# A change to a kernel

A Trainium2 kernel in Tile. Each change is traced through the code before it is run; then its result is given, and at the end why.

## The inputs

From the reference program:

~~~python
D_MODEL = 1024
BATCH = 1
SEQ = 256
DEPTH = 2
HEAD_DIM = 64
BLOCK = 128
A_GROUPS = ((128, 1), (512, 4), (2048, 16))
A_HEADS = 12
A_W = A_HEADS * HEAD_DIM
B_Q_HEADS = 16
B_KV_HEADS = 2
B_WINDOW = 128
B_QW = B_Q_HEADS * HEAD_DIM
B_KVW = B_KV_HEADS * HEAD_DIM
C_HEADS = 8
C_KEY_DIM = 64
C_VAL_DIM = 128
C_CHUNK = 128
C_QK = C_HEADS * C_KEY_DIM
C_V = C_HEADS * C_VAL_DIM
N_BRANCH = 3
D_FF = 2816
ROPE_THETA = 10000.0
LN_EPS = 1e-5
ALPHA = (2.0 * DEPTH) ** 0.25
BETA = (8.0 * DEPTH) ** -0.25
IN_SPLITS = (A_W, A_W, A_W, A_W, A_W, A_W, A_W, A_W, A_W, B_QW, B_KVW, B_KVW, C_QK, C_QK, C_V, C_V, N_BRANCH * D_MODEL)
V_COLS = (2, 5, 8, 11, 14)
IN_COLS = sum(IN_SPLITS)
kernel_name = 'hybrid_dilated_swa_retention_macaron_deepnorm'
_drawn_inputs = setup_inputs
def setup_inputs(seed: int = 0) -> dict:
    key = jax.random.key(seed)
    ks = jax.random.split(key, 20)
    f32 = jnp.float32
    def nrm(k, shape, scale):
        return jax.random.normal(k, shape, f32) * scale
    x = jax.random.normal(ks[0], (BATCH, SEQ, D_MODEL), f32)
    offsets = jax.random.randint(ks[1], (BATCH, 1), 0, 4096, dtype=jnp.int32)
    positions = (jnp.arange(SEQ, dtype=jnp.int32)[None, :] + offsets).astype(jnp.int32)
    col_scale = jnp.concatenate([jnp.full((n,), BETA if i in V_COLS else 1.0, f32) for i, n in enumerate(IN_SPLITS)])
    w_in = nrm(ks[2], (DEPTH, D_MODEL, IN_COLS), D_MODEL ** -0.5) * col_scale
    gate_bias = nrm(ks[3], (DEPTH, N_BRANCH * D_MODEL), 0.02)
    attn_sinks = nrm(ks[4], (DEPTH, B_Q_HEADS), 0.5)
    w_proj_a = nrm(ks[5], (DEPTH, A_W, D_MODEL), BETA * A_W ** -0.5)
    w_proj_b = nrm(ks[6], (DEPTH, B_QW, D_MODEL), BETA * B_QW ** -0.5)
    w_proj_c = nrm(ks[7], (DEPTH, C_V, D_MODEL), BETA * C_V ** -0.5)
    w_out = nrm(ks[8], (DEPTH, D_MODEL, D_MODEL), BETA * D_MODEL ** -0.5)
    ffn1_up = nrm(ks[9], (DEPTH, D_MODEL, 2 * D_FF), D_MODEL ** -0.5)
    ffn1_down = nrm(ks[10], (DEPTH, D_FF, D_MODEL), BETA * D_FF ** -0.5)
    ffn2_up = nrm(ks[11], (DEPTH, D_MODEL, 2 * D_FF), D_MODEL ** -0.5)
    ffn2_down = nrm(ks[12], (DEPTH, D_FF, D_MODEL), BETA * D_FF ** -0.5)
    ln1_g = 1.0 + nrm(ks[13], (DEPTH, D_MODEL), 0.02)
    ln1_b = nrm(ks[14], (DEPTH, D_MODEL), 0.02)
    ln2_g = 1.0 + nrm(ks[15], (DEPTH, D_MODEL), 0.02)
    ln2_b = nrm(ks[16], (DEPTH, D_MODEL), 0.02)
    ln3_g = 1.0 + nrm(ks[17], (DEPTH, D_MODEL), 0.02)
    ln3_b = nrm(ks[18], (DEPTH, D_MODEL), 0.02)
    return {'x': x, 'positions': positions, 'w_in': w_in, 'gate_bias': gate_bias, 'attn_sinks': attn_sinks,
            'w_proj_a': w_proj_a, 'w_proj_b': w_proj_b, 'w_proj_c': w_proj_c, 'w_out': w_out,
            'ffn1_up': ffn1_up, 'ffn1_down': ffn1_down, 'ffn2_up': ffn2_up, 'ffn2_down': ffn2_down,
            'ln1_g': ln1_g, 'ln1_b': ln1_b, 'ln2_g': ln2_g, 'ln2_b': ln2_b, 'ln3_g': ln3_g, 'ln3_b': ln3_b}
def setup_inputs(seed=0):
    import zlib
    import numpy as np
    out = dict(_drawn_inputs(seed))
    spreads = {}
    factors = {'gate_bias': 64.0, 'attn_sinks': 25.19, 'w_proj_a': 4.295, 'w_proj_b': 4.003}
    for name, (base, spread) in spreads.items():
        noise = np.random.default_rng([zlib.crc32(name.encode()), seed]).standard_normal(out[name].shape)
        drawn = base * np.exp(spread * noise) if base else spread * noise
        out[name] = __import__('jax').numpy.asarray(drawn.astype(out[name].dtype))
    for name, factor in factors.items():
        out[name] = (out[name] * factor).astype(out[name].dtype)
    return out
~~~

## The kernel

This version passes the check below. Parts that the changes do not touch are left out, as marked.

~~~python
import math
from collections import deque
from contextlib import ExitStack
import numpy as np
import concourse.bass as bass
import concourse.tile as tile
from concourse import mybir
F32 = mybir.dt.float32
F32R = mybir.dt.float32r
BF16 = mybir.dt.bfloat16
I32 = mybir.dt.int32
AF = mybir.ActivationFunctionType
OP = mybir.AluOpType
PS = bass.MemoryType.PSUM
S, D, DEPTH, DFF = 256, 1024, 2, 2816
NA, HB, HC = 12, 16, 8
ALPHA = float(np.float32((2.0 * DEPTH) ** 0.25))
EPS = float(np.float32(1e-5))
NEG = -1e30
AW = 768
OFF_QB = 9 * AW
OFF_KB = OFF_QB + 1024
OFF_CQ = OFF_KB + 256
OFF_CK = OFF_CQ + 512
OFF_CV = OFF_CK + 512
OFF_CG = OFF_CV + 1024
OFF_G = OFF_CG + 1024
NEAR_ORDER = np.concatenate([np.arange(r, 128, 4) for r in range(4)])
HEAD_ORDER = np.array([16 * (n // 32) + n % 16 + 32 * (n % 32 // 16) for n in range(64)])
SWAP = [i ^ 16 for i in range(32)]
def up_cols(j):
    return np.concatenate([np.arange(256 * j, 256 * j + 256), DFF + np.arange(256 * j, 256 * j + 256)])
def a_cols(part, s):
    return part * AW + 256 * s + np.arange(256)
def roped(cols):
    return cols.reshape(-1, 64)[:, HEAD_ORDER].reshape(-1)
def mixer_chunks():
    out = []
    for n in range(2):
        out.append(("cv", n, OFF_CV + 512 * n + np.arange(512)))
    out.append(("cq", 0, roped(OFF_CQ + np.arange(512))))
    out.append(("ck", 0, roped(OFF_CK + np.arange(512))))
    for n in range(2):
        out.append(("bq", n, roped(OFF_QB + 512 * n + np.arange(512))))
    aqk = lambda s, g: out.append(("aqk", (s, g), np.concatenate([roped(a_cols(3 * g, s)), roped(a_cols(3 * g + 1, s))])))
    out.append(("bkv", 0, np.concatenate([roped(OFF_KB + np.arange(128)), OFF_KB + 128 + np.arange(128), a_cols(2, 0)])))
    for n in range(2):
        out.append(("cg", n, OFF_CG + 512 * n + np.arange(512)))
    for s in range(3):
        for g in range(3):
            aqk(s, g)
        if s == 1:
            out.append(("av0", 0, np.concatenate([a_cols(2, 1), a_cols(2, 2)])))
        out.append(("avf", s, np.concatenate([a_cols(5, s), a_cols(8, s)])))
    return out
def k_groups(kt):
    r = kt % 4
    return ([(0, r)] if r else []) + [(k, 4) for k in range(r, kt, 4)]
def plan():
    out = []
    std = lambda n: 512 * n + np.arange(512)
    def ffn(w):
        for j in range(11):
            out.append((w + "_up", "up", j, up_cols(j), 8))
        for n in range(2):
            out.append((w + "_down", "down", n, std(n), 22))
    ffn("ffn1")
    for kind, arg, cols in mixer_chunks():
        out.append(("w_in", kind, arg, cols, 8))
    gate = lambda b, n: out.append(("w_in", "gate", (b, n), OFF_G + 1024 * b + std(n), 8))
    proj = lambda b, n, w, kt: out.append((w, "proj", (b, n), std(n), kt))
    for n in range(2):
        proj(1, n, "w_proj_b", 8)
    for n in range(2):
        gate(1, n)
    for b, w, kt in ((2, "w_proj_c", 8), (0, "w_proj_a", 6)):
        for n in range(2):
            gate(b, n)
            proj(b, n, w, kt)
    for n in range(2):
# ... lines 81 to 83 left out
def unit_order():
    p = plan()
    units = [(c, k, n) for c, (_, _, _, _, kt) in enumerate(p) for k, n in k_groups(kt)]
    return p, units
def masks():
    i = np.arange(256)
    near = 128 + NEAR_ORDER[:, None] - i
    far = np.arange(128)[:, None] % 64 - i[:64]
    d = i[128:, None] - i
    ok = [(near >= 0) & (near <= 128), far >= 0, (far >= 0) & (far % 4 == 0), (d >= 0) & (d <= 127)]
    return np.ascontiguousarray(np.where(np.concatenate(ok, axis=1), 0.0, NEG).astype(np.float32))
def decay():
    f = np.float32
    h = np.arange(HC, dtype=f)
    lg = np.log1p(-np.exp2(f(-5.0) - h))
    i = np.arange(256, dtype=f)
    rel = i[None, :] - np.arange(128, dtype=f)[:, None]
    t = np.exp(lg[:, None, None] * np.maximum(rel, f(0.0)))
    t = np.where(rel >= 0, t, f(0.0)) * f(0.125)
    return np.ascontiguousarray(t.transpose(1, 0, 2)).astype(f)
class Kernel:
    PREP = 3
    STAGE = 3
    SLABS = 8
    def __init__(self, ctx, tc, a):
        self.tc, self.nc, self.a = tc, tc.nc, a
        self.ctx = ctx
        pool = lambda n, **k: ctx.enter_context(tc.tile_pool(name=n, **k))
        self.per = pool("per", bufs=1)
        self.wst = pool("wst", bufs=self.STAGE)
# ... lines 114 to 116 left out
        self.pt = pool("pt", bufs=1, space=PS)
        self.p1 = pool("p1", bufs=1, space=PS)
        self.tasks, self.fresh = [[], []], []
        self.pairs = []
        self.last = -3
        self.waiting = deque()
        self.now = 0
    def start(self, gen):
        self.fresh.append(gen)
    def queue(self, gen, kind):
        self.waiting.append((self.now + 2, gen, kind))
    def step(self, gens):
        alive = []
        for g in gens:
            try:
                next(g)
                alive.append(g)
            except StopIteration:
                pass
        return alive
    def tick(self, half):
        self.pairs = self.step(self.pairs)
        alive = self.step(self.tasks[half])
        kind = self.waiting and self.waiting[0][0] <= self.now and self.waiting[0][2]
        if kind and {"two": half == 1, "pair": self.now >= self.last + 4, "quad": not self.pairs}[kind]:
            g = self.waiting.popleft()[1]
            next(g)
            (alive if kind == "two" else self.pairs).append(g)
            self.last = self.now
        self.tasks[half] = alive + self.fresh
        self.fresh = []
        self.now += 1
    def busy(self):
        return self.waiting or self.fresh or self.pairs or self.tasks[0] or self.tasks[1]
    def drain(self):
        while self.busy():
            self.tick(0)
            self.tick(1)
    def build_units(self):
        self.chunks, self.units = [], []
        off = 0
        for l in range(DEPTH):
            p, us = unit_order()
            base = len(self.chunks)
            for c, (w, kind, arg, cols, kt) in enumerate(p):
                self.chunks.append(dict(layer=l, gemm=w, kind=kind, arg=arg, kt=kt, left=[0, 0], ps=[None, None],
                                        idx=c))
            for c, k, n in us:
                self.units.append((base + c, k, n, off))
                off += 128 * n * 512
        for c, k, n, _ in self.units:
# ... lines 168 to 172 left out
    def dma_until(self, u):
        while self.dma_next <= min(u, len(self.units) - 1):
            _, _, n, off = self.units[self.dma_next]
            t = self.wst.tile([128, 4, 512], F32, name="ws")
            w = self.a["w"]
            src = bass.AP(tensor=w.tensor, offset=w.offset + off, ap=[[n * 512, 128], [1, n * 512]])
            self.nc.sync.dma_start(t[:, :n].rearrange("p k n -> p (k n)"), src)
            self.staged[self.dma_next] = t
            self.dma_next += 1
    def dma_early(self, v, k):
        _, _, n, off = self.units[v]
        if k == 0:
            self.staged[v] = self.wst.tile([128, 4, 512], F32, name="ws")
            self.ready[v] = tuple(self.whl.tile([128, 4, 512], F32R, name=x) for x in ("wh", "wl"))
            self.dma_next = self.hi_next = self.lo_next = v + 1
        w = self.a["w"]
        self.nc.sync.dma_start(self.staged[v][:, k], bass.AP(tensor=w.tensor, offset=w.offset + off + 512 * k,
                                                             ap=[[n * 512, 128], [1, 512]]))
    def split_early(self, v, ks):
        for k in ks:
            self.split(*(x[:, k] for x in self.ready[v]), self.staged[v][:, k])
        if k == 3:
            self.dma_until(v + self.STAGE)
    def hi_until(self, u):
        while self.hi_next <= min(u, len(self.units) - 1):
            v = self.hi_next
            n = self.units[v][2]
            self.dma_until(v)
            wh = self.whl.tile([128, 4, 512], F32R, name="wh")
            wl = self.whl.tile([128, 4, 512], F32R, name="wl")
            self.ready[v] = (wh, wl)
            self.nc.scalar.activation(wh[:, :n], self.staged[v][:, :n], AF.Copy)
            self.hi_next += 1
    def lo_until(self, u):
        self.hi_until(u)
        while self.lo_next <= min(u, len(self.units) - 1):
            v = self.lo_next
            n = self.units[v][2]
            ws = self.staged.pop(v)
            wh, wl = self.ready[v]
            self.nc.vector.tensor_tensor(wl[:, :n], ws[:, :n], wh[:, :n].bitcast(F32), op=OP.subtract)
            self.lo_next += 1
            self.dma_until(v + self.STAGE)
    def mm_unit(self, u, t, mid=None, tick=False):
        nc = self.nc
        c, k0, n, _ = self.units[u]
        ch = self.chunks[c]
        if ch["ps"][t] is None:
            ch["ps"][t] = self.acc.tile([128, 512], F32, name="acc")
        ps = ch["ps"][t]
        wh, wl = self.ready[u]
        if k0 == 0 and t == 0:
            if ch["kind"] == "avf" and ch["arg"] == 2:
                assert self.b_done == 4
                self.queue_yT(1, 8)
            elif ch["kind"] == "gate" and ch["arg"] == (2, 0):
                self.queue_yT(2, 8)
            elif ch["kind"] == "gate" and ch["arg"] == (0, 0):
                self.drain()
                self.queue_yT(0, 6)
        ch["left"][t] -= 1
        parts = self.parts(ch, t)
        for i, (c0, c1, f) in enumerate(parts):
            for k in range(n):
                if mid and k == n // 2:
                    mid()
                pairs = f(k0 + k, wh[:, k], wl[:, k])
                for j, (a, b) in enumerate(pairs):
                    first = k0 + k == 0 and i == 0 and j == 0
                    last = ch["left"][t] == 0 and k == n - 1 and j == 2
                    nc.tensor.matmul(ps[:, c0:c1], a, b, start=first, stop=last, skip_group_check=len(parts) > 1)
        if tick:
            self.tick(t)
        if ch["left"][t] == 0:
            getattr(self, "done_" + ch["kind"])(ch, t, ps)
            ch["ps"][t] = None
    def parts(self, ch, t):
        kind = ch["kind"]
        def pairs(k):
            if kind == "down":
                return self.hT[0][:, k], self.hT[1][:, k]
            if kind in ("proj", "out"):
                hi, lo = (self.mT if kind == "out" else self.yT[ch["arg"][0]])[k // 4]
                return hi[:, k % 4], lo[:, k % 4]
            return self.xT[0][:, k], self.xT[1][:, k]
        def tokens(i, order, c0=0, c1=512):
            def f(k, wh, wl):
                h, l = (order(v, i) for v in pairs(k))
                return (l, wh[:, c0:c1]), (h, wl[:, c0:c1]), (h, wh[:, c0:c1])
            return f
        def channels(b):
            def f(k, wh, wl):
                h, l = pairs(k)
                c = slice(128 * b, 128 * b + 128)
                return (wl[:, c], h), (wh[:, c], l), (wh[:, c], h)
            return f
        nat = lambda v, i: v[:, 128 * i:128 * i + 128]
        if kind in ("cq", "ck", "bq", "aqk", "gate", "proj") or kind == "up" and ch["arg"] > 1 or kind == "bkv" and t == 0:
# ... lines 271 to 274 left out
    def setup(self):
        nc, a = self.nc, self.a
        self.x = [self.per.tile([128, 1024], F32, name=f"x{t}") for t in range(2)]
        self.ident = self.per.tile([128, 128], F32, name="ident")
# ... lines 279 to 292 left out
        self.xT = [self.per.tile([128, 8, 256], F32R, name=f"xT{i}") for i in range(2)]
        self.mask = self.per.tile([128, 640], F32, name="mask")
        self.sink = self.per.tile([128, DEPTH, HB], F32, name="sink")
        self.nhalf = self.per.tile([128, 4], F32, name="nhalf")
        nc.vector.memset(self.nhalf, -0.5)
        self.cos = self.per.tile([128, 256], F32, name="cos")
        self.sin = self.per.tile([128, 256], F32, name="sin")
        self.gbias = self.per.tile([128, DEPTH, 3, 8], F32, name="gbias")
        self.st = [self.per.tile([128, 2, 6], F32, name=f"st{t}") for t in range(2)]
    def warm_up(self, n):
        if n == 6:
            self.zero = self.fp.tile([128, 512], BF16, name="zero")
            self.nc.vector.memset(self.zero, 0.0)
            self.warm = self.p1.tile([128, 512], F32, name="S", bufs=2)
        for _ in range(n):
            self.nc.tensor.matmul(self.warm, self.zero[:, :128], self.zero, start=True, stop=True)
    def late_setup(self):
        nc, a, p = self.nc, self.a, self.fp
        sk, ps = a["attn_sinks"], a["pos"]
        pos = p.tile([128, 256], I32, name="pos")
        freq = p.tile([128, 2], F32, name="freq")
# ... lines 314 to 323 left out
        ang = p.tile([128, 256], F32, name="ang")
        n = p.tile([128, 256], F32, name="n")
# ... lines 326 to 341 left out
        nc.scalar.activation(self.sin, ang, AF.Sin, scale=freq[:, 1:2])
# ... lines 343 to 348 left out
    def load_gain(self, queue, which, l, tiles):
        self.g, self.b = tiles
        for t, n in ((self.g, "g"), (self.b, "b")):
            v = self.a[f"ln{which}_{n}"]
            queue.dma_start(t, bass.AP(tensor=v.tensor, offset=v.offset + l * D, ap=[[0, 128], [1, D]]))
    def split(self, hi, lo, ps):
        self.nc.scalar.activation(hi, ps, AF.Copy)
        self.nc.vector.tensor_tensor(lo, ps, hi.bitcast(F32), op=OP.subtract)
    def x_transposes(self, t, js=(0, 1)):
        nc = self.nc
        for j in js:
            pool, tag, n = ((self.pt, "T", 1), (self.p1, "S", 2))[j]
            ps = pool.tile([128, 4, 128], F32, name=tag, bufs=n)
            for k in range(4):
                c = 512 * j + 128 * k
                nc.tensor.transpose(ps[:, k], self.x[t][:, c:c + 128], self.ident)
            sl = lambda v: v[:, 4 * j:4 * j + 4, 128 * t:128 * t + 128]
            self.split(sl(self.xT[0]), sl(self.xT[1]), ps)
    def residual(self, t, n, ps, scale):
        nc = self.nc
        xs = self.x[t][:, 512 * n:512 * n + 512]
        nc.vector.scalar_tensor_tensor(xs, xs, scale, ps, op0=OP.mult, op1=OP.add)
        nc.vector.bn_stats(self.st[t][:, n], xs)
    def norm(self, t, eps):
        nc = self.nc
        mv = self.sml.tile([128, 2], F32, name="mv")
        nc.vector.bn_aggr(mv, self.st[t])
        rs = self.sml.tile([128, 1], F32, name="rs")
        nc.vector.tensor_scalar(rs, mv[:, 1:2], eps, None, op0=OP.add)
        nc.gpsimd.tensor_tensor(rs, rs, self.nhalf[:, 0:1], op=OP.pow)
        for n in range(2):
            sl = slice(512 * n, 512 * n + 512)
            xs = self.x[t][:, sl]
            nc.vector.scalar_tensor_tensor(xs, xs, mv[:, 0:1], self.g[:, sl], op0=OP.subtract, op1=OP.mult)
            nc.vector.scalar_tensor_tensor(xs, xs, rs, self.b[:, sl], op0=OP.mult, op1=OP.add)
    def done_up(self, ch, t, ps):
        nc, j = self.nc, ch["arg"]
        if j > 1:
            if t == 0:
                self.sa = self.fp.tile([128, 512], F32, name="sa", bufs=2)
                nc.scalar.activation(self.sa, ps, AF.Silu)
                return
            h = self.fp.tile([128, 2, 256], F32, name="h", bufs=2)
# ... lines 392 to 394 left out
        sa = self.fp.tile([128, 512], F32, name="sa", bufs=2)[:, :256]
        nc.scalar.activation(sa, ps[:, :256], AF.Silu)
        if t == 0:
            self.h = self.fp.tile([128, 2, 256], F32, name="h", bufs=2)
# ... lines 399 to 401 left out
    def h_transposes(self, j, h):
        nc = self.nc
        ps = self.pt.tile([128, 2, 256], F32, name="T")
        for b in range(2):
            for t in range(2):
                nc.tensor.transpose(ps[:, b, 128 * t:128 * t + 128], h[:, t, 128 * b:128 * b + 128], self.ident)
        self.split(self.hT[0][:, 2 * j:2 * j + 2], self.hT[1][:, 2 * j:2 * j + 2], ps)
        yield
    def done_down(self, ch, t, ps):
        n = ch["arg"]
        self.residual(t, n, ps, 2.0 * ALPHA)
        if n == 1:
            self.norm(t, 4.0 * EPS)
    def rope(self, dst, ps):
        nc = self.nc
        n = ps.shape[1]
        t1, t2 = (self.mp.tile([128, 2, 256], F32, name="rt", bufs=3)[:, :n] for _ in range(2))
        trig = lambda v: v[:, None, :].to_broadcast([128, n, 256])
        nc.vector.stream_shuffle(t2, ps, SWAP)
        nc.vector.tensor_tensor(t1, ps, trig(self.cos), op=OP.mult)
        nc.vector.tensor_tensor(t2, t2, trig(self.sin), op=OP.mult)
        dst(t1, t2)
    def roped(self, half, ps, slab, order="nat"):
        dst = slab[:, 2 * half:2 * half + 2]
        ps = ps.rearrange("p (b t) -> p b t", b=2)
        def add(t1, t2):
            if order == "nat":
                self.nc.vector.tensor_tensor(dst, t1, t2, op=OP.add)
                return
            for b in range(2):
                if order == "quad":
                    v = lambda x: x[:, b].rearrange("p (a c) -> p c a", c=4)
                    d = dst[:, b].rearrange("p (c a) -> p c a", c=4)
                else:
                    v = lambda x: x[:, b].rearrange("p (t a c) -> p t c a", t=2, c=4)
                    d = dst[:, b].rearrange("p (t c a) -> p t c a", t=2, c=4)
                self.nc.vector.tensor_tensor(d, v(t1), v(t2), op=OP.add)
        self.rope(add, ps)
    def new_slab(self):
        return self.mp.tile([128, 4, 256], F32, name="slab", bufs=self.SLABS)
    def new_y(self, form="p (t c) -> p t c", n=2):
        d = dict(zip("bt" if n == 8 else "tc", (n, 2048 // n)))
        return self.mp.tile([128, 2048], F32, name="y", bufs=3).rearrange(form, **d)
    def done_aqk(self, ch, t, ps):
        s, g = ch["arg"]
        if t == 0:
            self.aqk[s, g] = self.new_slab()
        self.roped(t, ps, self.aqk[s, g], "quad" if g else "nat" if t else "near")
    def done_av0(self, ch, t, ps):
        if t == 0:
            self.vn = self.mp.tile([128, 2, 2, 256], F32, name="vn")
        self.nc.scalar.activation(self.vn[:, :, t], ps.rearrange("p (s c) -> p s c", s=2), AF.Copy)
    def done_avf(self, ch, t, ps):
        nc, s = self.nc, ch["arg"]
        if t == 0:
            self.vf[s] = self.mp.tile([128, 4, 256], F32, name="va", bufs=2)
            self.stage = self.new_slab().rearrange("p (t g) c -> p t g c", t=2)
        nc.scalar.activation(self.stage[:, t], ps.rearrange("p (g c) -> p g c", g=2), AF.Copy)
        for r in range(4):
            for g in range(2):
                p0 = 64 * g + 32 * t
                nc.gpsimd.dma_start(self.vf[s][p0:p0 + 32, r], self.stage[r::4, t, g])
        if t == 1:
            self.queue(self.a_quad(s), "quad")
    def done_bkv(self, ch, t, ps):
        nc = self.nc
        if t == 1:
            self.y[0] = self.new_y("p (b t) -> p b t", 8)
            nc.scalar.activation(self.y[0][:, 6:8], ps.rearrange("p (t c) -> p t c", t=2), AF.Copy)
            for n in range(2):
                for b in range(4):
                    self.queue(self.b_pair(n, b), "pair")
            return
        self.kb = self.mp.tile([128, 2, 256], F32, name="kb")
        self.vb = self.mp.tile([128, 2, 128], F32, name="vb")
        def add(t1, t2):
            for n in range(2):
                r = slice(64 * n, 64 * n + 64)
                for e in range(2):
                    nc.vector.tensor_tensor(self.kb[64 * e:64 * e + 64, n], t1[r, 0], t2[r, 0], op=OP.add)
        self.rope(add, ps[:, None, :256])
        vT = self.mp.tile([128, 512], F32, name="rt", bufs=3)
        nc.scalar.activation(vT[:, :256], ps[:, 256:], AF.Copy)
        self.start(self.vb_task(vT))
    def vb_task(self, vT):
        nc = self.nc
        ps = self.pt.tile([128, 2, 128], F32, name="T")
        for t in range(2):
            nc.tensor.transpose(ps[:, t], vT[:, 128 * t:128 * t + 128], self.ident)
        nc.scalar.activation(self.vb, ps, AF.Copy)
        yield
    def probs(self, spare=False):
        p = self.far_probs() if spare else self.mp.tile([128, 768], F32, name="an", bufs=2)
        return p[:, :768].rearrange("p (e k) -> p e k", e=2)
    def far_probs(self):
        return self.mp.tile([128, 1024], F32, name="af")
    def two_S(self):
        return [self.p1.tile([128, 512], F32, name="S", bufs=2) for _ in range(2)]
    def transpose_p(self, P, lo, hi, spare=False):
        nc = self.nc
        ps = self.p1.tile([128, 512], F32, name="S", bufs=2) if spare else self.pt.tile([128, 512], F32, name="T")
        for i in range(lo, hi):
            nc.tensor.transpose(ps[:, 128 * (i - lo):128 * (i - lo) + 128], P[:, 128 * i:128 * i + 128], self.ident)
        nc.scalar.activation(P[:, 128 * lo:128 * hi], ps[:, :128 * (hi - lo)], AF.Copy)
    def pair_scores(self, q, k):
        Sp = self.two_S()
        for t in range(2):
            for e in range(2):
                r = slice(64 * e, 64 * e + 64)
                self.nc.tensor.matmul(Sp[e][:, 128 * t:128 + 256 * t], q[r, 128 * t:128 * t + 128],
                                      k[r, :128 * t + 128], start=True, stop=True)
        return Sp
    def masked(self, P, Sp, mask, mx):
        self.nc.vector.tensor_tensor_reduce(out=P, in0=Sp, in1=mask, op0=OP.add, op1=OP.max, scale=1.0, scalar=-3e38,
                                            accum_out=mx)
    def exp(self, P, nm, den):
        self.nc.scalar.activation(P, P, AF.Exp, bias=nm, scale=0.125, accum_out=den)
    TILES = (slice(0, 128), slice(128, 384))
    def near_scores(self, s, b, stat):
        nc = self.nc
        k = self.aqk[s, 0]
        Sp = self.pair_scores(k[:, b], k[:, 2 + b])
        P = self.probs()
        mx = self.sml.tile([128, 2, 2], F32, name="mx")
        for e in range(2):
            for t in range(2):
                self.masked(P[:, e, self.TILES[t]], Sp[e][:, self.TILES[t]], self.mask[:, 128 - 128 * t:256], mx[:, t, e:e + 1])
        nc.vector.tensor_scalar(stat[:, 0, :, 2 * b:2 * b + 2], mx, -0.125, None, op0=OP.mult)
        for e in range(2):
            h = 2 * b + e
            for t in range(2):
                self.exp(P[:, e, self.TILES[t]], stat[:, 0, t, h:h + 1], stat[:, 1, t, h:h + 1])
        return P
    def far_scores(self, s, stat):
        nc = self.nc
        Sp = self.two_S()
        for b in range(2):
            for rp in range(2):
                for g in range(2):
                    k = self.aqk[s, g + 1]
                    c0 = 256 * b + 128 * rp + 64 * g
                    for e in range(2):
                        for c in range(2):
                            r = slice(64 * e, 64 * e + 64)
                            tq = slice(64 * (2 * rp + c), 64 * (2 * rp + c) + 64)
                            nc.tensor.matmul(Sp[e][64 * c:64 * c + 64, c0:c0 + 64], k[r, b, tq], k[r, 2 + b, tq],
                                             start=True, stop=True)
        P = self.far_probs()
        mx = self.sml.tile([128, 2, 4], F32, name="fx")
        for b in range(2):
            for e in range(2):
                h = 2 * b + e
                for rp in range(2):
                    c0 = 256 * b + 128 * rp
                    self.masked(P[:, 256 * h + 128 * rp:256 * h + 128 * rp + 128], Sp[e][:, c0:c0 + 128],
                                self.mask[:, 256:384], mx[:, rp, h:h + 1])
        nc.vector.tensor_scalar(stat[:, 0], mx, -0.125, None, op0=OP.mult)
        for h in range(4):
            for rp in range(2):
                self.exp(P[:, 256 * h + 128 * rp:256 * h + 128 * rp + 128], stat[:, 0, rp, h:h + 1], stat[:, 1, rp, h:h + 1])
        return P
    def a_quad(self, s):
        nc = self.nc
        new = lambda n: self.sml.tile([128, 2, 2, 4], F32, name=n, bufs=2)
        near, far, moved, f, w = (new(n) for n in ("near", "far", "moved", "af", "aw"))
        places = [(slice(32 * r, 32 * r + 32), t, slice(64 * (r % 2) + 32 * t, 64 * (r % 2) + 32 * t + 32), r // 2)
                  for r in range(4) for t in range(2)]
        P = []
        for b in range(2):
            P.append(self.near_scores(s, b, near))
            yield
            yield
        for rows, t, to, rp in places:
            nc.gpsimd.tensor_copy(moved[to, :, rp], near[rows, :, t])
        F = self.far_scores(s, far)
        yield
        yield
        top = self.sml.tile([128, 2, 4], F32, name="top", bufs=2)
        nc.vector.tensor_tensor(top, moved[:, 0], far[:, 0], op=OP.min)
        for g, x in enumerate((moved, far)):
            nc.vector.tensor_tensor(f[:, g], top, x[:, 0], op=OP.subtract)
        nc.scalar.activation(f, f, AF.Exp)
        for g, x in enumerate((moved, far)):
            nc.vector.tensor_tensor(w[:, g], f[:, g], x[:, 1], op=OP.mult)
        nc.vector.tensor_tensor(top, w[:, 0], w[:, 1], op=OP.add)
        nc.vector.reciprocal(top, top)
        for g in range(2):
            nc.vector.tensor_tensor(f[:, g], f[:, g], top, op=OP.mult)
        fn = self.sml.tile([128, 2, 4], F32, name="fn", bufs=2)
        for rows, t, to, rp in places:
            nc.scalar.activation(fn[rows, t], f[to, 0, rp], AF.Copy)
        yield
        yield
        for b in range(2):
            for e in range(2):
                for t in range(2):
                    sl = P[b][:, e, self.TILES[t]]
                    nc.scalar.activation(sl, sl, AF.Copy, scale=fn[:, t, 2 * b + e:2 * b + e + 1])
        for h in range(4):
            for rp in range(2):
                sl = F[:, 256 * h + 128 * rp:256 * h + 128 * rp + 128]
                nc.scalar.activation(sl, sl, AF.Copy, scale=f[:, 1, rp, h:h + 1])
        yield
        yield
        for x, n in ((P[0], 6), (P[1], 6), (F, 8)):
            x = x.rearrange("p e k -> p (e k)") if n == 6 else x
            self.transpose_p(x, 0, 4)
            self.transpose_p(x, 4, n, spare=True)
            yield
        yield
        self.a_values(s, P, F)
    def a_values(self, s, P, F):
        nc = self.nc
        U = self.p1.tile([128, 2, 256], F32, name="U")
        near = self.y[0][:, 6:8] if s == 0 else self.vn[:, s - 1]
        mm = lambda out, v, p, first, last: nc.tensor.matmul(out, v, p, start=first, stop=last, skip_group_check=True)
        for b in range(2):
            head = lambda e: (U[64 * e:64 * e + 64, b], slice(64 * (2 * b + e), 64 * (2 * b + e) + 64), P[b][:, e],
                              F[:, 256 * (2 * b + e):256 * (2 * b + e) + 256])
            for e in range(2):
                u, v, p, _ = head(e)
                mm(u.rearrange("p (r t a) -> p t r a", r=4, t=2), near[:, 0, v], p[:, 0:256], True, False)
            for e in range(2):
                u, v, p, _ = head(e)
                mm(u.rearrange("p (r t a) -> p t r a", r=4, t=2)[:, 1], near[:, 1, v], p[:, 256:384], False, False)
            for r in range(4):
                for e in range(2):
                    u, v, _, p = head(e)
                    mm(u[:, 64 * r:64 * r + 64], self.vf[s][:, r, v], p[:, 64 * r:64 * r + 64], False, r == 3)
        nc.scalar.activation(self.y[0][:, 2 * s:2 * s + 2].rearrange("p b (a r) -> p b r a", r=4),
                             U.rearrange("p b (r a) -> p b r a", r=4), AF.Copy)
    def done_bq(self, ch, t, ps):
        n = ch["arg"]
        if t == 0:
            self.bq[n] = self.new_slab()
            if n == 0:
                self.y[1] = self.new_y("p (b t) -> p b t", 8)
        self.roped(t, ps, self.bq[n])
    def b_pair(self, n, b):
        nc, l = self.nc, self.layer
        Sp = self.pair_scores(self.bq[n][:, b], self.kb[:, n])
        P = self.b_p[n, b] = self.probs((4 * n + b) % 3 == 2)
        mx, nm, den, es = (self.sml.tile([128, 2, 2], F32, name=x) for x in ("bmx", "bnm", "bden", "bes"))
        h = 8 * n + 2 * b
        for e in range(2):
            sk = self.sink[:, l, h + e:h + e + 1]
            for t in range(2):
                self.masked(P[:, e, self.TILES[t]], Sp[e][:, self.TILES[t]], self.mask[:, 512 - 128 * t:640], mx[:, e, t:t + 1])
            nc.vector.tensor_scalar(mx[:, e], mx[:, e], 0.125, sk, op0=OP.mult, op1=OP.max)
        nc.vector.tensor_scalar(nm, mx, -1.0, None, op0=OP.mult)
        for e in range(2):
            sk = self.sink[:, l, h + e:h + e + 1]
            for t in range(2):
                self.exp(P[:, e, self.TILES[t]], nm[:, e, t:t + 1], den[:, e, t:t + 1])
            nc.scalar.activation(es[:, e], mx[:, e], AF.Exp, bias=sk, scale=-1.0)
        yield
        yield
        nc.vector.tensor_tensor(den, den, es, op=OP.add)
        nc.vector.reciprocal(den, den)
        for e in range(2):
            for t in range(2):
                sl = P[:, e, self.TILES[t]]
                nc.scalar.activation(sl, sl, AF.Copy, scale=den[:, e, t:t + 1])
        yield
        yield
        x = P.rearrange("p e k -> p (e k)")
        self.transpose_p(x, 0, 4)
        yield
        self.transpose_p(x, 4, 6)
        if b % 2 == 0:
            return
        yield
        U = self.p1.tile([128, 2, 256], F32, name="U")
        v = self.vb[:, :, 64 * n:64 * n + 64]
        for i in range(2):
            p = self.b_p[n, b - 1 + i]
            for j in range(2):
                for e in range(2):
                    u = U[64 * e:64 * e + 64, i]
                    nc.tensor.matmul(u[:, 128 * j:], v[:, j], p[:, e, 256 * j:256 + 128 * j], start=j == 0, stop=j == 1,
                                     skip_group_check=True)
        nc.scalar.activation(self.y[1][:, 4 * n + b - 1:4 * n + b + 1], U, AF.Copy)
        self.b_done += 1
    def done_cq(self, ch, t, ps):
        if t == 0:
            self.cqk = [self.new_slab(), None]
        self.roped(t, ps, self.cqk[0])
    def done_ck(self, ch, t, ps):
        if t == 0:
            self.cqk[1] = self.new_slab()
        self.roped(t, ps, self.cqk[1])
        if t == 1:
            for p in range(HC // 2):
                self.queue(self.c_pair(p), "two")
            self.dec = []
            for i in range(2):
                d = self.new_slab()
                self.nc.gpsimd.dma_start(d, self.a["decay"][:, 4 * i:4 * i + 4])
                self.dec.append(d)
    def done_cg(self, ch, t, ps):
        nc, n = self.nc, ch["arg"]
        assert self.c_done >= 4 * n + 4
        z = self.mp.tile([128, 512], F32, name="rt", bufs=3)
        nc.scalar.activation(z, ps, AF.Silu)
        y = self.y[2][:, t, 512 * n:512 * n + 512]
        nc.vector.tensor_tensor(y, y, z, op=OP.mult)
    def done_cv(self, ch, t, ps):
        n = ch["arg"]
        if n == 0 and t == 0:
            self.y[2] = self.new_y()
        if t == 0:
            self.cv[n] = self.mp.tile([128, 4, 256], F32, name="va", bufs=2).rearrange("p (t a) c -> p t (a c)", t=2)
        self.nc.scalar.activation(self.cv[n][:, t], ps, AF.Copy)
    def c_pair(self, p):
        nc = self.nc
        Sp = self.two_S()
        Q, K = ([x[64 * e:64 * e + 64, p] for e in range(2)] for x in self.cqk)
# ... lines 719 to 722 left out
        A = self.probs(p == 2)
# ... lines 724 to 730 left out
        U = self.p1.tile([128, 2, 2, 128], F32, name="U")
# ... lines 732 to 737 left out
        st = self.sml.tile([128, 4, 6], F32, name="cst", bufs=2)
        mv = self.sml.tile([128, 4, 2], F32, name="cmv", bufs=2)
# ... lines 740 to 745 left out
        rs = self.sml.tile([128, 4], F32, name="crs", bufs=2)
# ... lines 747 to 754 left out
    def pair(self):
        return tuple(self.mp.tile([128, 4, 256], F32R, name="slab", bufs=self.SLABS) for _ in range(2))
    def queue_yT(self, br, nb):
        self.yT[br] = {}
        for half in range(2):
            self.tasks[half].append(self.yT_task(br, range(2 * half, nb, 4)))
    def yT_task(self, br, blocks):
        nc = self.nc
        for b in blocks:
            if b // 4 not in self.yT[br]:
                self.yT[br][b // 4] = self.pair()
            if br == 2:
                ps = self.pt.tile([128, 2, 256], F32, name="T")
# ... lines 768 to 776 left out
    def done_gate(self, ch, t, ps):
        nc, (br, n) = self.nc, ch["arg"]
        g = self.mp.tile([128, 512], F32, name="rt", bufs=3)
        self.gate[n, t] = g
        for i in range(2):
            sl = slice(256 * i, 256 * i + 256)
            b = 4 * n + 2 * t + i
            nc.scalar.activation(g[:, sl], ps[:, sl], AF.Sigmoid, bias=self.gbias[:, ch["layer"], br, b:b + 1])
        if br == 1:
            m = self.m[:, 2 * n + t]
            nc.vector.tensor_tensor(m, m, g, op=OP.mult)
    def done_proj(self, ch, t, ps):
        nc, (br, n) = self.nc, ch["arg"]
        if br == 1 and n == 0 and t == 0:
            self.m = self.mp.tile([128, 2048], F32, name="y", bufs=3).rearrange("p (n c) -> p n c", n=4)
# ... lines 792 to 796 left out
        nc.vector.tensor_tensor(g, ps, g, op=OP.mult)
        nc.vector.tensor_tensor(m, m, g, op=OP.add)
        if br == 0:
# ... lines 800 to 803 left out
            if n == 1 and t == 1:
                self.load_gain(self.nc.gpsimd, 2, ch["layer"], [self.mp.tile([128, 1024], F32, name="slab", bufs=self.SLABS)
                                                for _ in range(2)])
    def done_out(self, ch, t, ps):
        n = ch["arg"]
        self.residual(t, n, ps, ALPHA)
        if n == 1:
            self.norm(t, EPS)
    def open_phase(self, kind, l):
        es = ExitStack()
        if kind == "ffn":
            self.fp = es.enter_context(self.tc.tile_pool(name="ffn", bufs=1, reuse_waits="tile"))
            self.hT = [self.fp.tile([128, 22, 256], F32R, name=f"hT{i}") for i in range(2)]
        else:
            self.mp = es.enter_context(self.tc.tile_pool(name="mix", bufs=1, reuse_waits="tile"))
# ... lines 819 to 824 left out
    def run(self):
        self.build_units()
        self.setup()
        W = 3
# ... lines 829 to 835 left out
        for i, ((l, name), s, e) in enumerate(phases):
# ... lines 837 to 860 left out
            for u in range(first, e - W):
                if u == s + 8 and name != "mix":
                    self.load_gain(self.nc.sync, which[name], l, [self.fp.tile([128, 1024], F32, name=f"gain{j}") for j in range(2)])
# ... lines 864 to 884 left out
    def phase_name(self, c):
        g = self.chunks[c]["gemm"]
        return g[:4] if g.startswith("ffn") else "mix"
def build(tc, a):
    with ExitStack() as ctx:
        k = Kernel(ctx, tc, a)
        ctx.enter_context(tc.manual_schedule())
        k.run()
# ... lines 893 to 917 left out
def freq():
    inv = np.power(np.float32(10000.0), -np.arange(32, dtype=np.float32) / np.float32(32)).astype(np.float32)
    c = HEAD_ORDER[np.arange(128) % 64]
    return np.ascontiguousarray(np.stack([inv[c % 32], np.where(c < 32, -1.0, 1.0)], axis=1).astype(np.float32))
def kernel(**inputs):
# ... lines 923 to 926 left out
    for name, v in host_arrays(inputs).items():
        arrays[f"in_{name}_dram"] = v
        aps[name] = nc.dram_tensor(f"in_{name}_dram", v.shape, mybir.dt.from_np(v.dtype), kind="ExternalInput").ap()
    aps["out"] = nc.dram_tensor("out_0_dram", (1, S, D), F32, kind="ExternalOutput").ap()
# ... lines 931 to 935 left out
~~~

## The check

Each version is built for the chip and then run in the instruction-level simulator with its race detector on. The run must end, and the outputs must be finite and agree with the reference within bounds. A version can fail by a data race, a semaphore race, a deadlock, NaN or inf, wrong values, a read of memory that it has not written, or a refusal by the build. The simulator fills memory that was never written with NaN and refuses most reads of bytes that still belong to an earlier tile. Tile gives a tile its slot at its first write; tiles of one tag take their slots in the order in which the code first writes them, while other ready work may be reordered; a deadlock over slots is found when the kernel is built.

## Change 1, to the kernel above

~~~diff
--- before.py
+++ after.py
@@ -36,16 +36,17 @@
     return cols.reshape(-1, 64)[:, HEAD_ORDER].reshape(-1)
 def mixer_chunks():
     out = []
-    for n in range(2):
-        out.append(("cv", n, OFF_CV + 512 * n + np.arange(512)))
+    bq = lambda n: out.append(("bq", n, roped(OFF_QB + 512 * n + np.arange(512))))
     out.append(("cq", 0, roped(OFF_CQ + np.arange(512))))
     out.append(("ck", 0, roped(OFF_CK + np.arange(512))))
     for n in range(2):
-        out.append(("bq", n, roped(OFF_QB + 512 * n + np.arange(512))))
-    aqk = lambda s, g: out.append(("aqk", (s, g), np.concatenate([roped(a_cols(3 * g, s)), roped(a_cols(3 * g + 1, s))])))
-    out.append(("bkv", 0, np.concatenate([roped(OFF_KB + np.arange(128)), OFF_KB + 128 + np.arange(128), a_cols(2, 0)])))
+        out.append(("cv", n, OFF_CV + 512 * n + np.arange(512)))
+    bq(0)
     for n in range(2):
         out.append(("cg", n, OFF_CG + 512 * n + np.arange(512)))
+    bq(1)
+    out.append(("bkv", 0, np.concatenate([roped(OFF_KB + np.arange(128)), OFF_KB + 128 + np.arange(128), a_cols(2, 0)])))
+    aqk = lambda s, g: out.append(("aqk", (s, g), np.concatenate([roped(a_cols(3 * g, s)), roped(a_cols(3 * g + 1, s))])))
     for s in range(3):
         for g in range(3):
             aqk(s, g)
@@ -118,7 +119,7 @@
         self.p1 = pool("p1", bufs=1, space=PS)
         self.tasks, self.fresh = [[], []], []
         self.pairs = []
-        self.last = -3
+        self.room = {"pair": 0, "quad": 0}
         self.waiting = deque()
         self.now = 0
     def start(self, gen):
@@ -138,11 +139,12 @@
         self.pairs = self.step(self.pairs)
         alive = self.step(self.tasks[half])
         kind = self.waiting and self.waiting[0][0] <= self.now and self.waiting[0][2]
-        if kind and {"two": half == 1, "pair": self.now >= self.last + 4, "quad": not self.pairs}[kind]:
+        if kind and (half == 1 if kind == "two" else self.now >= self.room[kind]):
             g = self.waiting.popleft()[1]
             next(g)
             (alive if kind == "two" else self.pairs).append(g)
-            self.last = self.now
+            if kind != "two":
+                self.room = {"pair": self.now + 3, "quad": self.now + (7 if kind == "pair" else 15)}
         self.tasks[half] = alive + self.fresh
         self.fresh = []
         self.now += 1
@@ -225,7 +227,7 @@
             if ch["kind"] == "avf" and ch["arg"] == 2:
                 assert self.b_done == 4
                 self.queue_yT(1, 8)
-            elif ch["kind"] == "gate" and ch["arg"] == (2, 0):
+            elif ch["kind"] == "gate" and ch["arg"] == (1, 0):
                 self.queue_yT(2, 8)
             elif ch["kind"] == "gate" and ch["arg"] == (0, 0):
                 self.drain()
@@ -497,12 +499,17 @@
         return self.mp.tile([128, 1024], F32, name="af")
     def two_S(self):
         return [self.p1.tile([128, 512], F32, name="S", bufs=2) for _ in range(2)]
-    def transpose_p(self, P, lo, hi, spare=False):
+    def transposes(self, groups, spare):
         nc = self.nc
         ps = self.p1.tile([128, 512], F32, name="S", bufs=2) if spare else self.pt.tile([128, 512], F32, name="T")
-        for i in range(lo, hi):
-            nc.tensor.transpose(ps[:, 128 * (i - lo):128 * (i - lo) + 128], P[:, 128 * i:128 * i + 128], self.ident)
-        nc.scalar.activation(P[:, 128 * lo:128 * hi], ps[:, :128 * (hi - lo)], AF.Copy)
+        copies, c = [], 0
+        for P, lo, hi in groups:
+            n = 128 * (hi - lo)
+            for i in range(lo, hi):
+                nc.tensor.transpose(ps[:, c + 128 * (i - lo):c + 128 * (i - lo) + 128], P[:, 128 * i:128 * i + 128], self.ident)
+            copies.append((P[:, 128 * lo:128 * hi], ps[:, c:c + n]))
+            c += n
+        return lambda: [nc.scalar.activation(d, x, AF.Copy) for d, x in copies]
     def pair_scores(self, q, k):
         Sp = self.two_S()
         for t in range(2):
@@ -517,23 +524,20 @@
     def exp(self, P, nm, den):
         self.nc.scalar.activation(P, P, AF.Exp, bias=nm, scale=0.125, accum_out=den)
     TILES = (slice(0, 128), slice(128, 384))
-    def near_scores(self, s, b, stat):
-        nc = self.nc
-        k = self.aqk[s, 0]
-        Sp = self.pair_scores(k[:, b], k[:, 2 + b])
+    def near_max(self, Sp, b, stat):
         P = self.probs()
         mx = self.sml.tile([128, 2, 2], F32, name="mx")
         for e in range(2):
             for t in range(2):
                 self.masked(P[:, e, self.TILES[t]], Sp[e][:, self.TILES[t]], self.mask[:, 128 - 128 * t:256], mx[:, t, e:e + 1])
-        nc.vector.tensor_scalar(stat[:, 0, :, 2 * b:2 * b + 2], mx, -0.125, None, op0=OP.mult)
+        self.nc.vector.tensor_scalar(stat[:, 0, :, 2 * b:2 * b + 2], mx, -0.125, None, op0=OP.mult)
+        return P
+    def near_exp(self, P, b, stat):
         for e in range(2):
             h = 2 * b + e
             for t in range(2):
                 self.exp(P[:, e, self.TILES[t]], stat[:, 0, t, h:h + 1], stat[:, 1, t, h:h + 1])
-        return P
-    def far_scores(self, s, stat):
-        nc = self.nc
+    def far_scores(self, s):
         Sp = self.two_S()
         for b in range(2):
             for rp in range(2):
@@ -544,72 +548,86 @@
                         for c in range(2):
                             r = slice(64 * e, 64 * e + 64)
                             tq = slice(64 * (2 * rp + c), 64 * (2 * rp + c) + 64)
-                            nc.tensor.matmul(Sp[e][64 * c:64 * c + 64, c0:c0 + 64], k[r, b, tq], k[r, 2 + b, tq],
-                                             start=True, stop=True)
-        P = self.far_probs()
+                            self.nc.tensor.matmul(Sp[e][64 * c:64 * c + 64, c0:c0 + 64], k[r, b, tq], k[r, 2 + b, tq],
+                                                  start=True, stop=True)
+        return Sp
+    FAR = [(h, rp, slice(256 * h + 128 * rp, 256 * h + 128 * rp + 128)) for h in range(4) for rp in range(2)]
+    def far_max(self, Sp, stat):
+        F = self.far_probs()
         mx = self.sml.tile([128, 2, 4], F32, name="fx")
-        for b in range(2):
-            for e in range(2):
-                h = 2 * b + e
-                for rp in range(2):
-                    c0 = 256 * b + 128 * rp
-                    self.masked(P[:, 256 * h + 128 * rp:256 * h + 128 * rp + 128], Sp[e][:, c0:c0 + 128],
-                                self.mask[:, 256:384], mx[:, rp, h:h + 1])
-        nc.vector.tensor_scalar(stat[:, 0], mx, -0.125, None, op0=OP.mult)
-        for h in range(4):
-            for rp in range(2):
-                self.exp(P[:, 256 * h + 128 * rp:256 * h + 128 * rp + 128], stat[:, 0, rp, h:h + 1], stat[:, 1, rp, h:h + 1])
-        return P
+        for h, rp, sl in self.FAR:
+            c0 = 256 * (h // 2) + 128 * rp
+            self.masked(F[:, sl], Sp[h % 2][:, c0:c0 + 128], self.mask[:, 256:384], mx[:, rp, h:h + 1])
+        self.nc.vector.tensor_scalar(stat[:, 0], mx, -0.125, None, op0=OP.mult)
+        return F
     def a_quad(self, s):
         nc = self.nc
         new = lambda n: self.sml.tile([128, 2, 2, 4], F32, name=n, bufs=2)
         near, far, moved, f, w = (new(n) for n in ("near", "far", "moved", "af", "aw"))
         places = [(slice(32 * r, 32 * r + 32), t, slice(64 * (r % 2) + 32 * t, 64 * (r % 2) + 32 * t + 32), r // 2)
                   for r in range(4) for t in range(2)]
+        k = self.aqk[s, 0]
+        def move(i):
+            for rows, t, to, rp in places:
+                nc.gpsimd.tensor_copy(moved[to, i, rp], near[rows, i, t])
         P = []
         for b in range(2):
-            P.append(self.near_scores(s, b, near))
+            Sp = self.pair_scores(k[:, b], k[:, 2 + b])
             yield
+            P.append(self.near_max(Sp, b, near))
             yield
-        for rows, t, to, rp in places:
-            nc.gpsimd.tensor_copy(moved[to, :, rp], near[rows, :, t])
-        F = self.far_scores(s, far)
-        yield
+            self.near_exp(P[b], b, near)
+        move(0)
+        Sp = self.far_scores(s)
+        yield
+        F = self.far_max(Sp, far)
+        move(1)
         yield
         top = self.sml.tile([128, 2, 4], F32, name="top", bufs=2)
         nc.vector.tensor_tensor(top, moved[:, 0], far[:, 0], op=OP.min)
         for g, x in enumerate((moved, far)):
             nc.vector.tensor_tensor(f[:, g], top, x[:, 0], op=OP.subtract)
+        for h, rp, sl in self.FAR:
+            self.exp(F[:, sl], far[:, 0, rp, h:h + 1], far[:, 1, rp, h:h + 1])
+        yield
         nc.scalar.activation(f, f, AF.Exp)
+        yield
         for g, x in enumerate((moved, far)):
             nc.vector.tensor_tensor(w[:, g], f[:, g], x[:, 1], op=OP.mult)
         nc.vector.tensor_tensor(top, w[:, 0], w[:, 1], op=OP.add)
         nc.vector.reciprocal(top, top)
         for g in range(2):
             nc.vector.tensor_tensor(f[:, g], f[:, g], top, op=OP.mult)
+        yield
         fn = self.sml.tile([128, 2, 4], F32, name="fn", bufs=2)
         for rows, t, to, rp in places:
             nc.scalar.activation(fn[rows, t], f[to, 0, rp], AF.Copy)
-        yield
-        yield
         for b in range(2):
             for e in range(2):
                 for t in range(2):
                     sl = P[b][:, e, self.TILES[t]]
                     nc.scalar.activation(sl, sl, AF.Copy, scale=fn[:, t, 2 * b + e:2 * b + e + 1])
-        for h in range(4):
-            for rp in range(2):
-                sl = F[:, 256 * h + 128 * rp:256 * h + 128 * rp + 128]
-                nc.scalar.activation(sl, sl, AF.Copy, scale=f[:, 1, rp, h:h + 1])
-        yield
-        yield
-        for x, n in ((P[0], 6), (P[1], 6), (F, 8)):
-            x = x.rearrange("p e k -> p (e k)") if n == 6 else x
-            self.transpose_p(x, 0, 4)
-            self.transpose_p(x, 4, n, spare=True)
-            yield
-        yield
-        self.a_values(s, P, F)
+        yield
+        for h, rp, sl in self.FAR:
+            nc.scalar.activation(F[:, sl], F[:, sl], AF.Copy, scale=f[:, 1, rp, h:h + 1])
+        yield
+        x = [p.rearrange("p e k -> p (e k)") for p in P]
+        a = self.transposes([(x[0], 0, 4)], False), self.transposes([(x[0], 4, 6), (x[1], 0, 2)], True)
+        yield
+        for c in a:
+            c()
+        a = self.transposes([(x[1], 2, 6)], True)
+        yield
+        a()
+        a = self.transposes([(F, 0, 4)], False), self.transposes([(F, 4, 8)], True)
+        yield
+        for c in a:
+            c()
+        yield
+        U = self.a_values(s, P, F)
+        yield
+        nc.scalar.activation(self.y[0][:, 2 * s:2 * s + 2].rearrange("p b (a r) -> p b r a", r=4),
+                             U.rearrange("p b (r a) -> p b r a", r=4), AF.Copy)
     def a_values(self, s, P, F):
         nc = self.nc
         U = self.p1.tile([128, 2, 256], F32, name="U")
@@ -628,8 +646,7 @@
                 for e in range(2):
                     u, v, _, p = head(e)
                     mm(u[:, 64 * r:64 * r + 64], self.vf[s][:, r, v], p[:, 64 * r:64 * r + 64], False, r == 3)
-        nc.scalar.activation(self.y[0][:, 2 * s:2 * s + 2].rearrange("p b (a r) -> p b r a", r=4),
-                             U.rearrange("p b (r a) -> p b r a", r=4), AF.Copy)
+        return U
     def done_bq(self, ch, t, ps):
         n = ch["arg"]
         if t == 0:
@@ -640,6 +657,7 @@
     def b_pair(self, n, b):
         nc, l = self.nc, self.layer
         Sp = self.pair_scores(self.bq[n][:, b], self.kb[:, n])
+        yield
         P = self.b_p[n, b] = self.probs((4 * n + b) % 3 == 2)
         mx, nm, den, es = (self.sml.tile([128, 2, 2], F32, name=x) for x in ("bmx", "bnm", "bden", "bes"))
         h = 8 * n + 2 * b
@@ -649,25 +667,26 @@
                 self.masked(P[:, e, self.TILES[t]], Sp[e][:, self.TILES[t]], self.mask[:, 512 - 128 * t:640], mx[:, e, t:t + 1])
             nc.vector.tensor_scalar(mx[:, e], mx[:, e], 0.125, sk, op0=OP.mult, op1=OP.max)
         nc.vector.tensor_scalar(nm, mx, -1.0, None, op0=OP.mult)
+        yield
         for e in range(2):
             sk = self.sink[:, l, h + e:h + e + 1]
             for t in range(2):
                 self.exp(P[:, e, self.TILES[t]], nm[:, e, t:t + 1], den[:, e, t:t + 1])
             nc.scalar.activation(es[:, e], mx[:, e], AF.Exp, bias=sk, scale=-1.0)
         yield
-        yield
         nc.vector.tensor_tensor(den, den, es, op=OP.add)
         nc.vector.reciprocal(den, den)
+        yield
         for e in range(2):
             for t in range(2):
                 sl = P[:, e, self.TILES[t]]
                 nc.scalar.activation(sl, sl, AF.Copy, scale=den[:, e, t:t + 1])
         yield
-        yield
         x = P.rearrange("p e k -> p (e k)")
-        self.transpose_p(x, 0, 4)
-        yield
-        self.transpose_p(x, 4, 6)
+        a = self.transposes([(x, 4, 6)], True), self.transposes([(x, 0, 4)], False)
+        yield
+        for c in a:
+            c()
         if b % 2 == 0:
             return
         yield
@@ -680,6 +699,7 @@
                     u = U[64 * e:64 * e + 64, i]
                     nc.tensor.matmul(u[:, 128 * j:], v[:, j], p[:, e, 256 * j:256 + 128 * j], start=j == 0, stop=j == 1,
                                      skip_group_check=True)
+        yield
         nc.scalar.activation(self.y[1][:, 4 * n + b - 1:4 * n + b + 1], U, AF.Copy)
         self.b_done += 1
     def done_cq(self, ch, t, ps):
~~~

### Trace

1. The diff, hunk by hunk.
- `mixer_chunks`: the order becomes cq, ck, cv0, cv1, bq0, cg0, cg1, bq1, bkv, then aqk/av0/avf.
- `tick`: `last` becomes `room`. A pair holds the next pair off 3 ticks and a quad 7; a quad holds a quad off 15.
- `mm_unit`: `queue_yT(2, 8)` moves from gate (2,0) to gate (1,0). Tags T and slab.
- `transposes`: returns its copies as a lambda. Tags S and T stay live across a yield.
- Near/far helpers are split into scores, max and exp. Tags S, an, af, mx, fx.
- `a_quad`: 17 segments. `a_values` returns U, copied one segment later.
- `b_pair`: 9 segments for odd b. The copy of U is also deferred.

2. Host order. `host_arrays` is partly left out, but `plan()` and `unit_order()` carry columns and kinds together, so weights follow chunks if it uses them. cq now comes first, in channel form: `pairs(k)` gives `self.xT[0][:, k]`, all 256 tokens. cv used token form, 128 tokens per t. Could the phase opening run t = 0 before `x_transposes(1)`? Token form for `up` with `arg` 0 and 1 hints at such an opening. The calls lie in the omitted lines of `run`, so this stays an open risk.

3. Tick count. `k_groups(8)` gives (0,4),(4,4): two units, hence four ticks per chunk if `run` ticks once per unit and half. That call is left out; the counts below assume it.

4. c_pairs. Let ck end with now = N; the ready time is N+2. The "two" kind needs half 1, so starts are N+3, N+5, N+7, N+9. cv0 occupies N..N+3 and cv1 N+4..N+7. Is cv[0] whole when pair 0 reads it? The tick at N+3 runs the first segment before `done_cv` t=1; the next segment is at N+5, after it. Pair 2 starts at N+7 and continues at N+9, after cv1. The reading segment of `c_pair` is omitted; a yield between scores and values suffices. y[2] is made at cv0 t=0, before pair 0 starts.
- The assert in `done_cg`: cg0 occupies N+12..N+15 and cg1 N+16..N+19. In the old order bq0, bq1, bkv also put cg0 at N+12, so the margin after ck is unchanged.

5. b_pairs. Set tick 0 at bkv. `done_bkv` t=1 queues at now=4, ready at 6. Starts are 6, 9, 12, 15, 18, 21, 24, 27. Segments: 0 scores, 1 max, 2 exp, 3 reciprocal, 4 scale, 5 transposes, 6 copies, 7 U matmuls, 8 U copy. The last b_done increment is at 27+8=35. avf (2) occupies 52..55, so `assert self.b_done == 4` holds.

6. Quads. a_quad(0) is queued at 20 and ready at 22, but stands behind the pairs; room is 27+7=34. a_quad(1) is ready at 42, room 49. a_quad(2) is ready at 58, room 64. Each ends 16 ticks after its start: 50, 65, 80. gate (0,0) is near 88 and calls `drain()` first, so y[0] is complete for `queue_yT(0, 6)`.

7. Tag S, two slots. Could an allocation come before the read that frees it? Pair i holds both from s to s+1. Its transposes take one at s+5 and their copies come at s+6. Pair i+1 holds S from s+3 to s+4. Pair i+2 starts at s+6 after `self.step(self.pairs)` has issued the copies. Pair 7 copies at 33 and the quad starts at 34. Inside the quad: 0→1, 2→3, 4→5, 11→12, 12→13 with copies before the new transposes, 13→14. The next quad starts at offset 15. Closed by list order and room.

8. Tag T, one slot, now held across a tick. A yT_task for br 2 running in that gap would put its T transposes and a ScalarE split ahead of the pending copy: a slot cycle. Held ticks: pairs at s+5; quads at 45, 47, 60, 62, 75, 77, each until the next tick. vb_task runs at tick 5, before the first hold at 11. `queue_yT(2, 8)` at gate (1,0) runs from tick 64; two blocks per half finish near 67 with one yield each. The old place, gate (2,0) at 72..75, would meet the hold at 75; the moved line avoids it. br 1 does not enter the printed T branch, though the rest is omitted.

9. Tag U, one slot. Odd pairs use it at 16→17, 22→23, 28→29, 34→35; quads at 49→50, 64→65, 79→80. No overlap.

10. Tag an, two slots; af, one. Pair probs are written at 7, 10, (af 13), 16, 19, (af 22), 25, 28. Pair 1 issues its U matmuls at 16 before pair 3 writes an at 16, because it is older in the list. Pair 3 reads af at 22 before pair 5 writes it; pair 5 frees index 4 at 28 before pair 7 writes. Quad 0 writes an at 35 and 37, af at 39. Quad 1 writes at 50, 52, 54 after the reads at 49. Quad 2 writes at 65 after 64. Closed.

11. Slabs, eight slots. At 30: aqk(0,*) and aqk(1,*) are six, bq[1] being last read at 27 and the stage's DMAs already issued. At 52: aqk(2,*) three, aqk(1,1) and (1,2), plus two for yT(1): seven. Tick 53 reads the far slabs; tick 54 brings two more, and stage makes eight. From 64: yT[1] was last read at 63, aqk(2,*) three, yT(2) four: at most seven. `va`: vf[2] at 54 needs vf[0], last read at 49. `y`: m takes the slot of y[1], whose readers precede proj (1,0).

12. Statistics. near[:, 0] is written in segments 1 and 3, and `move(0)` is in 4. near[:, 1] is written in 2 and 4, and `move(1)` is in 5. far[:, 1] is written in 6 and read in 8. `moved` is fully covered by the eight places. The copies are SBUF to SBUF, legal on GpSimd. The quad tiles have bufs=2 and at most two quads overlap.

13. `transposes` operands. Groups [(x0,4,6),(x1,0,2)] fill 512 fp32 columns, one 2 KiB bank. Then x1 2..6 and F 0..4, 4..8. All six blocks of each P and eight of F are covered once. Each lambda has its own `copies`. The Trainium skill's PSUM page says a first_mm clears has_written bits, not data; transposes accumulate nothing, so neighbouring blocks survive. In `far_max`, h//2 and h%2 reproduce the old b and e.

14. Weighing. Every printed hold closes, the tightest being T at 75 against yT(2), closed by the move to gate (1,0). The riskiest new access is cq reading all of `xT` as the first mix chunk; its order against `x_transposes(1)` is unseen and would give wrong values if late. The printed lines show no failure, so a pass is forecast with real doubt.

Verdict before the run: it passes the check (chance of passing: 60 in 100).

### Result

The version passed the check.

## Why change 1 passed

A near version deadlocked:

~~~text
DeadlockException: Deadlock detected!
Tile T_5823 (needed by I-5824, InstMatmult from kernel.py::790) is waiting for a slot of tag 'T' (without tag= or offset=, a tile's tag is its name) of pool 'pt' (bufs=1); all of that tag's slots are held by T_5813.
Tile ws_5834 (needed by I-5835, InstDMACopy from kernel.py::181) is waiting for a slot of tag 'ws' (without tag= or offset=, a tile's tag is its name) of pool 'wst' (bufs=3); all of that tag's slots are held by ws_5570, ws_5645, ws_5740.
If the tiles on a line above must be live at the same time, raise bufs= for their tag or give some of them another tag.
  line 951, in kernel: with tile.TileContext(nc) as tc:
~~~

From that version to this one:

~~~diff
--- before.py
+++ after.py
@@ -228,5 +228,5 @@
                 assert self.b_done == 4
                 self.queue_yT(1, 8)
-            elif ch["kind"] == "gate" and ch["arg"] == (2, 0):
+            elif ch["kind"] == "gate" and ch["arg"] == (1, 0):
                 self.queue_yT(2, 8)
             elif ch["kind"] == "gate" and ch["arg"] == (0, 0):
~~~

The easiest break is tag T: one slot in pool `pt`. `transposes` now returns its copies as a lambda, so T stays held across a `yield`.

The counts assume one tick per unit and half; the call sits in left-out lines. With tick 0 at `bkv`, the quads start at 34, 49 and 64 and hold T at start+11 and start+13, each until the next tick. The last quad holds it from 75 to 76 and from 77 to 78.

With `ch["arg"] == (1, 0)`, `queue_yT(2, 8)` starts at 64. Its four blocks take T at 64 to 67, if each block yields once (body partly left out). That is after the copy at 63 and before 75.

The near version queued at gate (2, 0), tick 72, so a block fell at 75. `tick` steps `self.pairs` first, so the quad took T before the block asked, and its copy was still to be issued. The message says this: T_5823, for InstMatmult I-5824, waits while T_5813 holds the only slot. The ten ids fit two tiles and eight transposes, as in either held quad step. Tick 75 is likely; the message does not name the step. The `ws` line likely follows from the stall.

The slot rule comes from the message, the order from the code.

On a chip. No chip run of this version is shown, and a pass in the simulator leaves that open.

The trace in hindsight. The forecast was right, for the real cause. Step 8 decided it: "would meet the hold at 75" is where the near version's deadlock falls by the recount.

The recount confirms 17 and 9 segments, `b_done` complete at 35, quads ending at 50, 65 and 80, and slab totals of 7 and 8.

Step 14 is false in "the tightest being T at 75 against yT(2)": the last block is at 67, 8 ticks earlier, while T's copy at 63 is 1 tick before 64, and step 7's S handoff shares one tick.

Steps 2, 3, 4 and 8 rested on left-out lines of `run`, `c_pair` and `yT_task`. The pass does not settle the open doubt about `xT` under the first cq chunk: it shows outputs within bounds, not that `x_transposes(1)` came first.

To carry over. When a change holds a one-slot PSUM tile across a `yield`, list the ticks of every hold and check that no other task queued on that tag asks for it before the copy is issued.
